# A change to a kernel

A Trainium2 kernel in raw Bass. Each change is traced through the code before it is run; then its result is given, and at the end why.

## The inputs

From the reference program:

~~~python
D_MODEL = 2048
BATCH = 1
SEQ = 256
DEPTH = 1
DEC_BATCH = 8
DEC_SEQ = 4
PAST_LEN = 1024
PAGE_SIZE = 128
A_HEADS = 8
A_DQK = 128
A_DV = 256
A_QK_W = A_HEADS * A_DQK
A_V_W = A_HEADS * A_DV
A_CHUNK = 64
GATE_CAP = 15.0
B_HEADS = 16
B_Q_LORA = 512
B_KV_LORA = 512
B_NOPE = 128
B_ROPE = 64
B_QK = B_NOPE + B_ROPE
B_V = 128
ROPE_THETA = 10000.0
Q_BLOCK = 128
ATTN_SCALE = B_QK ** -0.5
D_FF = 5632
CONV_W = 3
EPS = 1e-6
IN_SPLITS = (A_QK_W, A_QK_W, A_V_W, A_V_W, A_HEADS, A_HEADS, B_Q_LORA, B_KV_LORA, B_ROPE, D_MODEL, D_MODEL)
D_IN = sum(IN_SPLITS)
kernel_name = 'hybrid_mlstm_mla_convffn_step'
~~~

The reference program's inputs, by name, type and shape:

~~~text
x_prompt: float32 [1, 256, 2048]
x_sample: float32 [8, 4, 2048]
cache_kv_latent: float32 [1, 80, 128, 512]
cache_k_rope: float32 [1, 80, 128, 64]
state_mlstm_C: float32 [1, 8, 8, 128, 256]
state_mlstm_n: float32 [1, 8, 8, 128]
state_mlstm_m: float32 [1, 8, 8]
state_conv: float32 [1, 8, 2, 11264]
page_table: int32 [8, 8]
g_attn_norm: float32 [1, 2048]
w_in: float32 [1, 2048, 11344]
b_gates: float32 [1, 16]
g_q_a: float32 [1, 512]
w_uq: float32 [1, 512, 16, 192]
g_qk_nope_q: float32 [1, 128]
g_qk_rope_q: float32 [1, 32]
g_kv_a: float32 [1, 512]
w_uk: float32 [1, 512, 16, 128]
w_uv: float32 [1, 512, 16, 128]
g_qk_nope_k: float32 [1, 128]
g_qk_rope_k: float32 [1, 32]
g_mlstm_out: float32 [1, 2048]
w_branch_a: float32 [1, 2048, 2048]
w_branch_b: float32 [1, 2048, 2048]
w_out: float32 [1, 2048, 2048]
g_ffn_norm: float32 [1, 2048]
w_up: float32 [1, 2048, 11264]
w_conv: float32 [1, 3, 11264]
b_conv: float32 [1, 11264]
w_down: float32 [1, 5632, 2048]
~~~

## The kernel

This version passes the check below. Parts that the changes do not touch are left out, as marked.

~~~python
from contextlib import ExitStack
import math
import numpy as np
import concourse.bass as bass
from concourse import mybir
F32 = mybir.dt.float32
F32R = mybir.dt.float32r
I32 = mybir.dt.int32
ALU = mybir.AluOpType
ACT = mybir.ActivationFunctionType
AX = mybir.AxisListType
P = 128
D = 2048
KC = D // P
S_P, NB, S_S = 256, 8, 4
N_S = NB * S_S
T = S_P + N_S
TILES = [(0, 128), (128, 128), (256, 32)]
# ... lines 19 to 22 left out
BH, QL, KVL, NOPE, ROPE, BV = 16, 512, 512, 128, 64, 128
# ... lines 24 to 27 left out
FF = 5632
FC = FF // P
CW = 3
# ... lines 31 to 34 left out
GRP = FC // 2
KD = GRP // 2
class At:
    def __init__(self, c, step=0, i=None):
        self.c, self.step, self.i = c, step, i
    def __add__(self, k):
        return At(self.c + k, self.step, self.i)
    def __sub__(self, k):
        return self + (-k)
    def of(self, mul=1, add=0):
        if self.i is None:
            return self.c * mul + add
        return self.i * (self.step * mul) + (self.c * mul + add)
    def div(self, n, add=0, mul=1):
        if self.i is None:
            return (self.c // n + add) * mul
        return self.i * (self.step // n * mul) + (self.c // n + add) * mul
    def mod(self, n):
        return self.c % n
def need(eng, sem, value):
    if isinstance(value, int) and value < 1:
        return
    eng.wait_ge(sem, value)
class Own:
    def __init__(self, sem):
        self.sem, self.count = sem, At(0)
# ... lines 61 to 71 left out
    parts, at, n = [], {}, 0
# ... lines 73 to 78 left out
        at[name] = (n, a.shape[0], a.shape[1])
# ... lines 80 to 116 left out
    parts, at, n = [], {}, 0
    row = np.arange(P)
    put("cosT", np.concatenate([np.cos(ang.astype(np.float64))[:, t, row % half][:TILES[t][1]] for t in range(3)], 0).T)
    put("sinT", np.concatenate([np.sin(ang.astype(np.float64))[:, t, row % half][:TILES[t][1]] for t in range(3)], 0).T)
    frm, to = row[:, None], row[None, :]
# ... lines 122 to 124 left out
def build(nc, A, O):
    ctx = ExitStack()
    def sb(stack, name, shape, dt=F32):
        return stack.enter_context(nc.sbuf_tensor(name, shape, dt))
    def lasting(name):
        return ctx.enter_context(nc.semaphore(name))
    phase_sems = []
    def sem(name):
        phase_sems.append(nc.alloc_semaphore(name=name))
        return phase_sems[-1]
# ... lines 135 to 149 left out
    with ctx:
        bank = [ctx.enter_context(nc.psum_tensor(f"bank{i}", [P, 512], F32)) for i in range(8)]
# ... lines 152 to 156 left out
        XB, WB = 4 * KC * T, 8 * KC * P
# ... lines 158 to 162 left out
        def arena(name, shape, at, dt=F32):
            assert at + 4 * math.prod(shape[1:]) <= 2 * XB + 2 * WB
            return nc.alloc_sbuf_tensor_at(name, shape, dt, offset=ARENA + at)
        out_rows = arena("out_rows", [P, 30 * P], XB)
# ... lines 167 to 174 left out
        def C(name, rows=None):
            o, r, n = where[name]
            return cst[0:(rows or r), o:o + n]
        ident = C("ident")
# ... lines 179 to 184 left out
        def store(eng, dst, src, add=1):
# ... lines 186 to 200 left out
        z_free = [lasting(f"z_free{s}") for s in range(4)]
        def w_load(sp, n, view, col, width=P, k0=0, kc=KC):
# ... lines 203 to 251 left out
        BLK, XKEY = 3 * NOPE, 2 * NOPE
# ... lines 253 to 272 left out
        AT_Z = AT_X + 28 * (XKEY + 2 * HH)
# ... lines 274 to 278 left out
        def pair_of_blocks(buf, at, step=1):
            return buf[:, at * BLK:(at + 2 * step) * BLK].rearrange("p (c x w) -> p c x w", c=2, x=step)[:, :, 0, :]
        def uk_op(g, op, part, plain=False):
# ... lines 282 to 294 left out
        def uk_key(g, op, part, plain=False):
# ... lines 296 to 315 left out
        def page_load(sp, b, j, slot, free=None):
# ... lines 317 to 326 left out
        e_st = [lasting("e_st0"), lasting("e_st1")]
# ... lines 328 to 385 left out
        def norm(buf, src, nch, gain, psum, H=None, L=None):
# ... lines 387 to 396 left out
        with ExitStack() as heads:
# ... lines 398 to 494 left out
            with nc.Block() as blk:
# ... lines 496 to 580 left out
                def _(pe):
# ... lines 582 to 741 left out
                    for h in range(BH + 3):
# ... lines 743 to 747 left out
                        if h == 1:
                            pe.wait_ge(kg_d, 1)
                            for t, (t0, n) in enumerate(TILES):
                                tr = pe.transpose(bank[4][:, t0:t0 + n], krr2[0:n, t].rearrange("p a e -> p (a e)"), ident[0:n, 0:n])
# ... lines 752 to 755 left out
                            for a in range(2):
                                at = slice(a * ROPE, (a + 1) * ROPE)
# ... lines 758 to 763 left out
                        if h == 2:
                            pe.wait_ge(s_ev, 1)
                            pe.wait_ge(q_t2, PAIRS)
                            for t in range(2):
                                tr = pe.transpose(bank[6][:, t * P:(t + 1) * P], s_sb[:, t * P:(t + 1) * P], ident)
# ... lines 769 to 812 left out
                    def scores(p):
# ... lines 814 to 822 left out
                        for t, (c0, c1) in enumerate(((0, P), (P, 3 * P))):
# ... lines 824 to 826 left out
                            for a in range(2):
                                h = 2 * p + a
                                at = slice(a * ROPE, (a + 1) * ROPE)
# ... lines 830 to 832 left out
                    def turn_p(h):
# ... lines 834 to 837 left out
                        for d in range(3):
                            tr = pe.transpose(bank[6][:, d * P:(d + 1) * P], sm[:, h % 4, d * P:(d + 1) * P], ident)
                        tr.then_inc(e_t, 1)
                    def values(h):
# ... lines 842 to 846 left out
                        cols = slice(h * BV, (h + 1) * BV)
# ... lines 848 to 871 left out
                def _(act):
# ... lines 873 to 889 left out
                    def quarter_high(n, g):
# ... lines 891 to 894 left out
                        part = slice(g * 4 * P, (g + 1) * 4 * P)
# ... lines 896 to 910 left out
                    def uq_high(p):
# ... lines 912 to 915 left out
                        h_ = uq_part("hi", p)
# ... lines 917 to 1085 left out
                def _(pool):
                    pool.wait_ge(w_landed[1], 16)
                    for g in range(4):
                        part = slice(g * 4 * P, (g + 1) * 4 * P)
# ... lines 1090 to 1115 left out
                def _(dve):
# ... lines 1117 to 1151 left out
                    def uq_low(p):
                        dve.wait_ge(uq_hi, p + 1)
                        w_ = chunk_of(p, GW).rearrange("p k (a e) -> p k a e", a=2)
                        h_, l_ = uq_part("hi", p), uq_part("lo", p)
# ... lines 1156 to 1294 left out
        with ExitStack() as ph:
            NJ = NPG + 1
            HQ = BH * S_S
# ... lines 1298 to 1354 left out
            olat = sb(ph, "olat", [P, LC, BH, N_S])
# ... lines 1356 to 1370 left out
            MT = spare[0:AH, 992:992 + 2 * T].rearrange("p (x t) -> p x t", x=2)
# ... lines 1372 to 1412 left out
            with nc.Block() as blk:
# ... lines 1414 to 1499 left out
                def _(pe):
# ... lines 1501 to 1547 left out
                    def new_turned():
                        pe.transpose(bM[:, 0:N_S], krr2[0:N_S, 2].rearrange("p a e -> p (a e)"), ident[0:N_S, 0:N_S])
                        pe.wait_ge(f_cr, 1)
                        for k in range(LC):
                            tr = pe.transpose(bM[:, (k + 1) * N_S:(k + 2) * N_S], c_rows[:, k * P:(k + 1) * P], ident[0:N_S, 0:N_S])
# ... lines 1553 to 1573 left out
                    def gates(j):
# ... lines 1575 to 1587 left out
                        if j == 2:
                            pe.wait_ge(g_a, 1)
                            for t, (q0, n) in enumerate(TILES):
                                tr = pe.transpose(b6[0:AH, P + q0:P + q0 + n], ga[0:n, t, :], ident[0:n, 0:n])
                            tr.then_inc(g_pe, 1)
                        if j == 4:
                            pe.wait_ge(g_m, 1)
                            for x in range(2):
                                for t, (q0, n) in enumerate(TILES):
                                    tr = pe.transpose(b6[0:n, (3 * x + t) * AH:(3 * x + t + 1) * AH], MT[:, x, q0:q0 + n], ident[0:AH, 0:AH])
# ... lines 1598 to 1603 left out
                    def values(b, j0, j1, last=False):
# ... lines 1605 to 1608 left out
                        for j in range(j0, j1):
                            if j == NPG:
                                for x in range(2):
                                    half, cols = slice(x * HQ, (x + 1) * HQ), slice(x * 2 * P, (x + 1) * 2 * P)
# ... lines 1613 to 1705 left out
                    for i, ready in enumerate((f_hq, f_hq2)):
                        pe.wait_ge(ready, 1)
                        for j in range(2):
                            tr = pe.transpose(bank[3 * i][:, j * P:(j + 1) * P], ol[:, (2 * i + j) * P:(2 * i + j + 1) * P], ident)
# ... lines 1710 to 1969 left out
                def _(dve):
# ... lines 1971 to 2157 left out
                    def gates(j):
# ... lines 2159 to 2172 left out
                        if j == 2:
# ... lines 2174 to 2177 left out
                            for i in range(2):
                                src, dst = run_s[:, i % 2], run_s[:, 1 - i % 2]
                                dve.tensor_tensor(dst[:, :, 2:], src[:, :, 2:], src[:, :, 1 - i:5 - i], ALU.max)
                                for s in range(4 * i, 4 * i + 4):
                                    src, dst = run[:, s % 2], run[:, 1 - s % 2]
# ... lines 2183 to 2283 left out
        N_A = N0 + 6 * AH
        GATES = 8
# ... lines 2286 to 2291 stand in the diff
        late = nc.sbuf_base - 4 * (KC - GATES) * T
        assert 8 * T + 48 * P <= 4 * (KC - GATES) * T
        DVE_ = DV + 1
        with ExitStack() as ph:
            qT_ = nc.alloc_sbuf_tensor_at("qT_m", [P, 2, T], F32, offset=late)
            kT_ = nc.alloc_sbuf_tensor_at("kT_m", [P, 2, 3 * P], F32, offset=late + 8 * T)
            vT_ = nc.alloc_sbuf_tensor_at("vT_m", [P, 2, 3 * P], F32, offset=late + 8 * T + 24 * P)
# ... lines 2299 to 2316 left out
            names = ("t kw vc0 vc1 qk w ex sc qm km num ds dn rd hn sq rt r2 hs ht y H L cp cpe cs csu nc ncp nall one fin").split()
            H = {x: sem("h_" + x) for x in names}
# ... lines 2319 to 2363 left out
            def heads_tensor(pe):
                def step(h, j):
                    a = h.mod(2)
                    if j == 0:
                        read_out(pe, h, 2)
                        need(pe, H["csu"], h.of(NB))
                        for t in range(3):
                            tr = pe.transpose(bank[4][:, t * P:(t + 1) * P], kT_[:, a, t * P:(t + 1) * P], ident)
                        tr.then_inc(H["t"], 1)
                        for t in range(3):
                            tr = pe.transpose(bank[5][:, t * P:(t + 1) * P], vT_[:, 0, t * P:(t + 1) * P], ident)
                        tr.then_inc(H["t"], 1)
                    if j == 1:
                        pe.wait_ge(H["kw"], h.of(3, 3))
                        read_out(pe, h, 3)
                        for t in range(3):
                            tr = pe.transpose(bank[4][:, t * P:(t + 1) * P], vT_[:, 1, t * P:(t + 1) * P], ident)
# ... lines 2381 to 2410 left out
                    if j >= 4:
# ... lines 2412 to 2418 left out
                        for g in range(4):
                            at = slice(g * N_S, (g + 1) * N_S)
# ... lines 2421 to 2435 left out
            def heads_scalar(act):
# ... lines 2437 to 2459 left out
                def step(h, j):
# ... lines 2461 to 2483 left out
                    if j == 3:
# ... lines 2485 to 2492 left out
                        act.activation(n_all[:, bass.ds(h.of(), 1)], Cp[:, a, DV:], ACT.Copy).then_inc(H["nall"], 1)
                    if j == 5:
                        act.wait_ge(H["csu"], h.of(NB, NB))
                        act.dma_start(O["mlstm_C_s"][0][:, bass.ds(h.of(), 1)].rearrange("b o d v -> d (b o) v"), Cs[:, a, :, 0:DV]).then_inc(c_out[a], 16)
                def heads_(h, n, blocks, chain):
                    for j in range(steps(h)):
                        if blocks:
                            if not (h.i is None and h.c == 0 and j < 2):
                                split_hi(act, n + (j + 1))
                            if h.i is None and h.c == AH:
                                act.wait_ge(w_done, N_A + j + 1)
                                act.activation(hT[:, j, :], bank[(N_A + j) % 4][:, 0:T], ACT.Sigmoid).then_inc(z_free[(N_A + j) % 4], 1)
# ... lines 2505 to 2512 left out
            def heads_gpsimd(pool):
# ... lines 2514 to 2522 left out
                        pool.tensor_tensor(km[:], kw[:, 2, :].unsqueeze(1).broadcast_to([P, 2, DQK]),
                                           C("row_of").unsqueeze(2).broadcast_to([P, 2, DQK]), ALU.mult).then_inc(H["km"], 1)
# ... lines 2525 to 2530 stand in the diff
                    a = h.mod(2)
                    col = bass.ds(h.of(), 1)
                    if j == 0:
# ... lines 2534 to 2536 left out
                        for t in range(3):
                            dve.tensor_scalar(kw[:, t, :], bank[4][:, t * P:(t + 1) * P], gwk[:, t, col], None, ALU.mult).then_inc(H["kw"], 1)
                        dve.wait_ge(c_in[a], h.div(2, 1, 16))
                        dve.tensor_copy(Cs[:, a, :, DV:].rearrange("p b o -> p (b o)"), nT[:, :, col].rearrange("p b o -> p (b o)")).then_inc(H["nc"], 1)
                    if j == 1:
                        dve.wait_ge(nm_in[a], h.div(2, 1, 16))
                        need(dve, H["sc"], h.of(2))
                        nm_ = nmb[:, a, :]
                        dve.scalar_tensor_tensor(W[:, 0:S_P], nm_[:, 0:S_P], ga[:, 0, col], seen_t, ALU.add, ALU.min).then_inc(H["w"], 1)
                        dve.scalar_tensor_tensor(W[:, S_P:3 * P], nm_[:, P:S_P], ga[:, 1, col], seen_t[:, 0:P], ALU.add, ALU.min).then_inc(H["w"], 1)
                        dve.scalar_tensor_tensor(W[0:N_S, 3 * P:], nm_[0:N_S, S_P:T], ga[0:N_S, 2, col], seen_t_s, ALU.add, ALU.min).then_inc(H["w"], 1)
# ... lines 2548 to 2553 left out
                    if j == 2:
                        dve.wait_ge(H["ds"], h.of(1, 1))
# ... lines 2556 to 2558 left out
                        for t in range(3):
                            dve.tensor_scalar(dn[:, t:t + 1], srcs[t][:, DV:DVE_], -1.0, gem[:, t, col], ALU.mult, ALU.max).then_inc(H["dn"], 1)
# ... lines 2561 to 2573 left out
                    if j == 3:
# ... lines 2575 to 2580 left out
                        for c in range(2):
                            dve.wait_ge(H["H"], h.of(2, c + 1))
                            at = bass.ds(h.of(2, c), 1)
                            dve.tensor_tensor(haL[:, at, :].rearrange("p o t -> p (o t)"), yh[:, c, :],
                                              haH[:, at, :].rearrange("p o t -> p (o t)").bitcast(F32), ALU.subtract).then_inc(H["L"], 1)
                    if j >= 4:
                        dve.wait_ge(H["cs"], h.of(2, j - 3))
                        for g in range(4):
                            b = 4 * (j - 4) + g
                            c_ = Cs[:, a, b, :]
                            dve.scalar_tensor_tensor(c_, c_, decb[:, b, col], bank[4 + g][:, 0:DVE_], ALU.mult, ALU.add).then_inc(H["csu"], 1)
                    if j == 5:
                        dve.wait_ge(H["csu"], h.of(NB, NB))
                        dve.tensor_copy(n_all[:, AH:].rearrange("p (b h) -> p b h", h=AH)[:, :, col].rearrange("p b o -> p (b o)"),
# ... lines 2595 to 2613 left out
        N_O = N_B + 2 * KC
        N_U = N_O + KC
        def chunk(t, c):
            return t[:, bass.ds(c.of(), 1), :].rearrange("p o t -> p (o t)")
        def out_load(sp, c, m):
            w_load(sp, c + (N_O + m), wo_v, c.of(P, m * P))
        def chunk_loop(eng, body, n, per):
# ... lines 2621 to 2626 stand in the diff
        hbL = nc.alloc_sbuf_tensor_at("hbL", [P, BH, T], F32R, offset=nc.sbuf_base - 4 * BH * T)
        sg = sb(hbs, "sg", [P, 2, T])
# ... lines 2629 to 2637 left out
                body(At(0, 2, i))
        def b_bodies(eng, body):
# ... lines 2640 to 2645 stand in the diff
                sp.wait_ge(cp_out[a], 8 * AH + 16)
            for s in range(2):
                sp.wait_ge(e_st[s], 16 * (BH // 4 + 1 - s))
            sp.dma_start(hb[:, :, 0:S_P], hb_dram).then_inc(hb_in, 16)
# ... lines 2650 to 2658 stand in the diff
            for i in range(GATES):
                n = At(N_A + GATES + i)
# ... lines 2661 to 2672 left out
        def branch_scalar(act):
            for i in range(GATES):
                split_hi(act, At(N_A + GATES + i + 1))
                for j, q0, q1 in HB_PIECES:
                    if j == i:
                        act.wait_ge(hb_in, 32)
                        act.activation(hbH[:, q0:q1, :], hb[:, q0:q1, :], ACT.Copy).then_inc(hb_h, 1)
            def gate(n, m):
                act.wait_ge(w_done, n.of(1, 1))
                act.activation(sg[:, m // 2, :], bank[n.mod(4)][:, 0:T], ACT.Sigmoid).then_inc(z_free[n.mod(4)], 1)
# ... lines 2683 to 2704 left out
        def branch_vector(dve):
            for i in range(GATES):
                n = At(N_A + GATES + i)
                split_lo(dve, n + 1)
                for j, (p, q0, q1) in enumerate(HB_PIECES):
                    if p == i:
                        dve.wait_ge(hb_h, j + 1)
                        dve.tensor_tensor(hbL[:, q0:q1, :], hb[:, q0:q1, :], hbH[:, q0:q1, :].bitcast(F32), ALU.subtract).then_inc(hb_l, 1)
                dve.wait_ge(w_done, n.of(1, 1))
                dve.tensor_tensor(hT[:, i, :], bank[n.mod(4)][:, 0:T], hT[:, i, :], ALU.mult).then_inc(z_free[n.mod(4)], 1)
            def pair_a(c):
                for m in range(4):
                    split_lo(dve, at_a(c, m + 1))
                    if m % 2:
                        z, g = at_a(c, m - 1), at_a(c, m)
                        dve.wait_ge(z_free[g.mod(4)], g.div(4, 1))
                        dve.tensor_tensor(chunk(hT, c + m // 2), bank[z.mod(4)][:, 0:T], sg[:, m // 2, :], ALU.mult).then_inc(z_free[z.mod(4)], 1)
            a_bodies(dve, pair_a)
            def low(q):
                dve.wait_ge(b_h, q.of(1, 1))
                dve.tensor_tensor(chunk(haL, q), chunk(hT, q), chunk(haH, q).bitcast(F32), ALU.subtract).then_inc(b_l, 1)
            def pair_b(c):
                for m in range(4):
                    split_lo(dve, at_b(c, m + 1))
                    if m % 2:
                        z, g = at_b(c, m - 1), at_b(c, m)
                        dve.wait_ge(z_free[g.mod(4)], g.div(4, 1))
                        dve.tensor_tensor(br[:, m // 2, :], bank[z.mod(4)][:, 0:T], sg[:, m // 2, :], ALU.mult).then_inc(z_free[z.mod(4)], 1)
                        dve.wait_ge(z_free[z.mod(4)], z.div(4, 1))
                        h_ = chunk(hT, c + m // 2)
                        dve.tensor_tensor(h_, h_, br[:, m // 2, :], ALU.add).then_inc(b_a, 1)
# ... lines 2736 to 2738 left out
            low(At(KC - 1))
        hbs.close()
# ... lines 2741 to 2756 stand in the diff
        cc = sb(ctx, "cc", [P, 2, 2, EXT])
        sqs = nc.alloc_sbuf_tensor_at("sqs", [P, 3, T], F32, offset=nc.sbuf_base - 16 * EXT)
        acc = sqs[:, 2, :]
# ... lines 2760 to 2773 stand in the diff
            return t[:, 2 + S_P:2 + S_P + NB * width].rearrange("p (b s) -> p b s", b=NB)
        def up_at(g, j, m):
            return At(N_U + PER_G * g + 2 * j.c + m, 2 * j.step, j.i)
        def down_at(g, c, m):
            return At(N_U + PER_G * g + 2 * GRP + 2 * c.c + m, 2 * c.step, c.i)
        def up_count(g, j, m):
            return At(2 * GRP * g + 2 * j.c + m, 2 * j.step, j.i)
        def conv_row(g, j, m):
            return j.of(1, g * GRP + m // 2 + m % 2 * FC)
        def up_load(sp, g, j, m):
            w_load(sp, up_at(g, j, m), up_v, j.of(P, (g * GRP + m // 2) * P + m % 2 * FF))
        def down_load(sp, g, c, m):
            w_load(sp, down_at(g, c, m), down_v, c.of(P, m // 2 * P), k0=g * GRP + m % 2 * KD, kc=KD)
        def up_bodies(eng, body):
# ... lines 2788 to 2790 left out
            with eng.Fori(KC // 2, GRP // 2 - 1) as i:
                body(At(0, 2, i), True)
            body(At(GRP - 2), True)
# ... lines 2794 to 2799 left out
        def last_up(j, m):
            return m >= 2 and j.i is None and j.c == GRP - 2
        def act_chunk(j, beyond, dst, ext):
            return chunk(ext, j - KC) if beyond else chunk(dst, j)
        def y_batch(c):
            return At(c.c // 2, c.step // 2, c.i)
        with nc.Block() as blk:
            @blk.sync
# ... lines 2808 to 2819 stand in the diff
                        sp.dma_start(xq[32 * q:32 * q + 32, c % 4, :].rearrange("i (b j) -> i b j", j=32), x_quads[:, :, part]).then_inc(xb_in[c % 4], 16)
                for c in range(KC):
# ... lines 2822 to 2825 left out
                    if c == 0:
                        sp.wait_ge(b_l, KC)
# ... lines 2828 to 2843 stand in the diff
                            if j.i is None and j.c == GRP - 2:
                                down_load(sp, g, At(0), m)
# ... lines 2846 to 2848 left out
                    def down(c):
                        for m in range(4):
                            if c.i is not None or c.c < KC - 2:
# ... lines 2852 to 2882 stand in the diff
                    out = bank[n.mod(4)][:, 0:T]
                    for k in range(KC):
                        pe.wait_ge(n_L, k + 1)
                        hi = ws["hi"][:, n.mod(2), k * P:(k + 1) * P]
# ... lines 2887 to 2913 stand in the diff
                            n = up_at(g, j, m)
                            if g == 0 and m == 0 and j.i is None and j.c == 0:
# ... lines 2916 to 2919 left out
                    def down(c):
                        start = c.i is None and c.c == 0
                        for m in range(4):
                            n = down_at(g, c, m)
                            k0 = m % 2 * KD
                            def ready(k):
                                if start and m == 0 and k == 0:
                                    pe.wait_ge(u_L, GRP * g + KD)
                                if start and m == 1 and k == KD - 1:
                                    pe.wait_ge(u_L, GRP * (g + 1))
                                elif start and m == 1 and k == 0:
# ... lines 2931 to 2947 stand in the diff
                    else:
# ... lines 2949 to 2963 stand in the diff
                    act.activation(xnH[:, c, :], hT[:, c, :], ACT.Copy, scale=vec[:, G_FFN + c:G_FFN + c + 1]).then_inc(n_H, 1)
                    need(act, n_acc, c - 1)
                    act.activation(sqs[:, c % 2, :], hT[:, c, :], ACT.Square).then_inc(n_sq, 1)
                for c in range(KC):
                    split_hi(act, At(N_O + c + 1))
                    if c == 0:
                        act.wait_ge(b_l, KC)
# ... lines 2971 to 2979 stand in the diff
                act.activation(rb[:], bank[7][:, 0:T], ACT.Sqrt, scale=1.0 / D, bias=eps).then_inc(n_rt, 1)
                for g in range(2):
                    def up(j, beyond=False):
                        for m in range(4):
                            n, u = up_at(g, j, m), up_count(g, j, m)
                            kind, a = m % 2, m // 2
                            split_hi(act, n + 2, kc=KD if last_up(j, m) else KC)
                            act.wait_ge(z_free[n.mod(4)], n.div(4, 1))
                            act.wait_ge(u_prev, u.of(1, 1))
                            k = At(GRP * g + j.c + a, j.step, j.i)
                            need(act, u_a, k.of(2, -2))
                            row = bass.ds(conv_row(g, j, m), 1)
                            w2 = cv[:, row, 2 * NB + 2:2 * NB + 3].rearrange("p o r -> p (o r)")
                            bias = cv[:, row, CR - 1:CR].rearrange("p o r -> p (o r)")
                            act.activation(cc[:, kind, a, 0:CE], e[:, kind, a, 2:], ACT.Identity, scale=w2, bias=bias).then_inc(u_id, 1)
                            if m % 2:
                                act.wait_ge(u_cv, u.of(2))
                                act.activation(sg_u[:, a, :], cc[:, 0, a, 0:CE], ACT.Sigmoid).then_inc(u_sg, 1)
# ... lines 2998 to 3039 stand in the diff
                heads_gpsimd(pool)
                pool.wait_ge(b_l, KC)
                pool.memset(e[:], 0.0).then_inc(u_zero, 1)
                for c in range(KC):
# ... lines 3044 to 3046 left out
                    else:
# ... lines 3048 to 3054 stand in the diff
                            n, u = up_at(g, j, m), up_count(g, j, m)
                            kind, a = m % 2, m // 2
                            row = cv[:, bass.ds(conv_row(g, j, m), 1), :].rearrange("p o r -> p (o r)")
                            prev = row[:, 0:2 * NB].rearrange("p (b s) -> p b s", b=NB)
                            es = samples(e[:, kind, a])
                            need(pool, u_cv, u.of(2, -6))
                            need(pool, u_new, u.of(1, -3))
# ... lines 3062 to 3077 stand in the diff
                branch_vector(dve)
                dve.wait_ge(b_l, KC)
                def added(c):
                    n = At(N_O + c)
                    if c >= 2:
                        before = At(N_O + c - 2)
                        dve.wait_ge(z_free[before.mod(4)], before.div(4, 1))
# ... lines 3085 to 3088 left out
                    dve.tensor_tensor(hT[:, c, :], bank[n.mod(4)][:, 0:T], xb[:, c % 2, :], ALU.add).then_inc(z_free[n.mod(4)], 1)
                def low(c):
# ... lines 3091 to 3102 stand in the diff
                dve.wait_ge(n_rt, 1)
                dve.reciprocal(rb[:], rb[:]).then_inc(n_r, 1)
                dve.wait_ge(u_zero, 1)
                dve.wait_ge(n_r, 1)
                for g in range(2):
                    def up(j, beyond=False):
                        for m in range(4):
                            n, u = up_at(g, j, m), up_count(g, j, m)
                            kind, a = m % 2, m // 2
                            dve.wait_ge(w_done, n.of(1, 1))
                            need(dve, u_new, u.of(1, -3))
                            z = bank[n.mod(4)]
                            dve.tensor_tensor(e[:, kind, a, 2:2 + S_P], z[:, 0:S_P], rb[:, 0:S_P], ALU.mult)
                            dve.tensor_tensor(samples(e[:, kind, a])[:, :, 2:], z[:, S_P:T].rearrange("p (b s) -> p b s", b=NB),
                                              rb[:, S_P:].rearrange("p (b s) -> p b s", b=NB), ALU.mult).then_inc(z_free[n.mod(4)], 1)
                            split_lo(dve, n + 2, kc=KD if last_up(j, m) else KC)
                            row = bass.ds(conv_row(g, j, m), 1)
                            c_ = cc[:, kind, a, 0:CE]
                            dve.wait_ge(z_free[n.mod(4)], n.div(4, 1))
                            dve.wait_ge(u_id, u.of(1, 1))
                            for s in range(2):
                                tap_ = cv[:, row, 2 * NB + 1 - s:2 * NB + 2 - s].rearrange("p o r -> p (o r)")
                                dve.scalar_tensor_tensor(c_, e[:, kind, a, 1 - s:1 - s + CE], tap_, c_, ALU.mult, ALU.add).then_inc(u_cv, 1)
                                dve.wait_ge(u_cv, u.of(2, s + 1))
                            if m % 2:
                                k = At(GRP * g + j.c + a, j.step, j.i)
# ... lines 3129 to 3139 left out
                    def down(c):
                        for m in range(4):
                            n = down_at(g, c, m)
# ... lines 3143 to 3155 stand in the diff
    "kv_latent_p": (1, 1, S_P, KVL), "k_rope_p": (1, 1, S_P, ROPE),
    "mlstm_C_p": (1, 1, AH, DQK, DV), "mlstm_n_p": (1, 1, AH, DQK), "mlstm_m_p": (1, 1, AH),
    "conv_p": (1, 1, CW - 1, 2 * FF),
    "kv_latent_s": (1, NB, S_S, KVL), "k_rope_s": (1, NB, S_S, ROPE),
    "mlstm_C_s": (1, NB, AH, DQK, DV), "mlstm_n_s": (1, NB, AH, DQK), "mlstm_m_s": (1, NB, AH),
    "conv_s": (1, NB, CW - 1, 2 * FF),
}
def kernel(**inputs):
# ... lines 3164 to 3167 left out
    for name, value in inputs.items():
        a = np.ascontiguousarray(value)
        arrays[f"in_{name}_dram"] = a
        ins[name] = nc.dram_tensor(f"in_{name}_dram", a.shape, mybir.dt.from_np(a.dtype), kind="ExternalInput").ap()
    for i, (name, shape) in enumerate(OUTPUTS.items()):
        outs[name] = nc.dram_tensor(f"out_{i}_dram", shape, F32, kind="ExternalOutput").ap()
# ... lines 3174 to 3176 left out
~~~

## The check

Each version is built for the chip and then run in the instruction-level simulator with its race detector on. The run must end, and the outputs must be finite and agree with the reference within bounds. A version can fail by a data race, a semaphore race, a deadlock, NaN or inf, wrong values, a read of memory that it has not written, or a refusal by the build. The simulator fills memory that was never written with NaN and refuses most reads of bytes that still belong to an earlier tile. The race detector takes semaphore waits and drains, with what follows from them, as order. Queue order serves between TensorE's matmuls and transposes, except in the row-tile case below; on another engine it does not order a compute instruction's write after an earlier compute instruction's read, whatever the distance. It also counts as data races, when nothing orders them, two engines on one PSUM bank and 32-partition quadrant, reads included; two matmuls from different row tiles of one tiling mode into one bank and quadrant; and two Pool instructions in which different Q7 cores both read or both write the same 16 partitions, the cores being counted from each operand's start partition. A wait on an engine's compute instruction covers its earlier compute instructions. Most reads of SBUF or PSUM bytes last written under another tensor's name are refused, padding included.

## Change 1, to the kernel above

~~~diff
--- before.py
+++ after.py
@@ -2286,6 +2286,8 @@
         def a_load(sp, i):
             c, gate = (i, True) if i < GATES else (i - GATES, False) if i < 2 * GATES else (i // 2, i % 2 == 1)
             w_load(sp, At(N_A + i), w_in_v if gate else wa_v, c * P + (O_GA if gate else 0))
+        rin = nc.alloc_sbuf_tensor_at("rin", [P, 2 * FC, 32], F32, offset=(nc.sbuf_usable_end - 4 * 2 * FC * 32) // 32 * 32)
+        rin_zero, rin_in = sem("rin_zero"), sem("rin_in")
         haH = sb(ctx, "haH", [P, KC, T], F32R)
         haL = sb(ctx, "haL", [P, KC, T], F32R)
         hT = sb(ctx, "hT", [P, KC, T])
@@ -2525,6 +2527,7 @@
                 def heads_(h, n, blocks, chain):
                     if chain:
                         step(h - 1, 0)
+                pool.memset(rin[:], 0.0).then_inc(rin_zero, 1)
                 head_pairs(pool, heads_)
             def heads_vector(dve):
                 def step(h, j):
@@ -2621,6 +2624,7 @@
             with eng.Fori(0, n // per - 1) as i:
                 body(At(0, per, i))
             body(At(n - per))
+        CR = 2 * NB + CW + 1
         hbs = ctx.enter_context(ExitStack())
         hbH = sb(hbs, "hbH", [P, BH, T], F32R)
         hb = sb(hbs, "hb", [P, BH, T])
@@ -2640,6 +2644,9 @@
             body(At(0))
             with eng.Fori(1, KC // 2) as i:
                 body(At(0, 2, i))
+        state_q = A["state_conv"][0].rearrange("b r (k q j) -> q (b r) k j", q=4, j=32)
+        taps_q = A["w_conv"][0].rearrange("r (k q j) -> q r k j", q=4, j=32)
+        bias_q = A["b_conv"].rearrange("r (k q j) -> q r k j", q=4, j=32)
         def branch_sync(sp):
             for a in range(2):
                 sp.wait_ge(c_out[a], 8 * AH)
@@ -2650,9 +2657,17 @@
             sp.dma_start(hb[:, :, S_P:], hbs_dram).then_inc(hb_in, 16)
             for i in range(GATES + 4, 2 * KC):
                 a_load(sp, i)
+            def conv_quadrant(q):
+                at = 32 * q
+                sp.dma_start(rin[at:at + 2 * NB], state_q[q]).then_inc(rin_in, 16)
+                sp.dma_start(rin[at + 2 * NB:at + 2 * NB + CW], taps_q[q]).then_inc(rin_in, 16)
+                sp.dma_start(rin[at + CR - 1:at + CR], bias_q[q]).then_inc(rin_in, 16)
+            sp.wait_ge(rin_zero, 1)
             for c in range(KC):
                 for m in range(2):
                     w_load(sp, At(N_B + 2 * c + m), w_in_v if m else wb_v, c * P + (O_GB if m else 0))
+                if c % 3 == 1 and c < 12:
+                    conv_quadrant(c // 3)
             for m in range(4):
                 out_load(sp, At(0), m)
         def branch_tensor(pe):
@@ -2741,16 +2756,16 @@
         def attention_ready(pe, c, k):
             if c == 0 and k in (0, KC - 2, KC - 1):
                 pe.wait_ge(b_l, max(k, KC - 3) + 1)
-        CR = 2 * NB + CW + 1
-        QF = 2 * FC // 8
+        CQ = 2 * FC // 4
         EXT = 2 + S_P + NB * (2 + S_S)
         CE = EXT - 2
         NX = GRP - KC
         PER_G = 2 * GRP + 2 * KC
-        cv = sb(ctx, "cv", [P, 2 * FC, CR + 2])
+        RW = 32
+        CV_TOP = (nc.sbuf_usable_end - 8 * 2 * FC * RW) // 32 * 32
+        cv = nc.alloc_sbuf_tensor_at("cv", [P, 2 * FC, RW], F32, offset=CV_TOP)
         axH = sb(ctx, "axH", [P, NX, T], F32R)
         axL = sb(ctx, "axL", [P, NX, T], F32R)
-        rin = nc.alloc_sbuf_tensor_at("rin", [CR, 2, QF * P], F32, offset=nc.sbuf_base - 8 * NX * T)
         xb = sb(ctx, "xb", [P, 2, T])
         xq = sb(ctx, "xq", [P, 4, T])
         e = sb(ctx, "e", [P, 2, 2, EXT])
@@ -2760,14 +2775,19 @@
         sg_u = sb(ctx, "sg_f", [P, 2, CE])
         a32 = sb(ctx, "a32", [P, 2, T])
         rb = sb(ctx, "rb_f", [P, T])
-        cvo, yb, yl = out_rows[:, 0:18 * P].rearrange("p (r m) -> p r m", m=P), out_rows[:, 18 * P:24 * P], out_rows[:, 24 * P:30 * P]
-        yb, yl = (b.rearrange("p (t m) -> p t m", t=3) for b in (yb, yl))
-        rin_in, r_t, r_ev = [sem("rin_in0"), sem("rin_in1")], sem("r_t"), sem("r_ev")
+        assert nc.sbuf_base <= CV_TOP
+        yq = out_rows[:, 0:2 * T].rearrange("p (a t) -> p a t", a=2)
+        yl = out_rows[:, 24 * P:30 * P].rearrange("p (t m) -> p t m", t=3)
+        r_ev = sem("r_ev")
         xb_in, xb_t = [sem(f"xb_in{s}") for s in range(4)], sem("xb_t")
         n_H, n_L, n_sq, n_acc, n_sum, n_rt, n_r = (sem("fn_" + x) for x in ("H", "L", "sq", "acc", "sum", "rt", "r"))
         (u_zero, u_prev, u_new, u_id, u_cv, u_sg, u_g, u_a, u_H, u_L) = (
             sem("u_" + x) for x in ("zero", "prev", "new", "id", "cv", "sg_u", "g", "a", "H", "L"))
-        c_t, c_ev, cvs_out, y_t, y_ev, y_out, y_last, y_mid = (sem(x) for x in ("cv_t", "cv_ev", "cv_out", "y_t", "y_ev", "y_out", "y_last", "y_mid"))
+        c_ev, cvs_out, yl_t, y_last, y_mid = (sem(x) for x in ("cv_ev", "cv_out", "yl_t", "y_last", "y_mid"))
+        y_t, y_out = [sem("y_t0"), sem("y_t1")], [sem("y_out0"), sem("y_out1")]
+        y_pq = O["y_prompt"][0].rearrange("(b i) d -> i b d", i=32)
+        conv_s = O["conv_s"][0].rearrange("b r (k q j) -> q (b r) k j", q=4, j=32)
+        conv_p = O["conv_p"][0, 0].rearrange("r (k q j) -> q r k j", q=4, j=32)
         y_p = O["y_prompt"][0].rearrange("(t p) d -> p t d", p=P)
         y_s = O["y_sample"].rearrange("b s d -> (b s) d")
         def samples(t, width=2 + S_S):
@@ -2808,12 +2828,6 @@
             def _(sp):
                 heads_sync(sp)
                 branch_sync(sp)
-                def rows(q):
-                    need(sp, r_t, q - 1)
-                    cols = slice(q * QF * P, (q + 1) * QF * P)
-                    sp.dma_start(rin[0:2 * NB, q % 2, :], A["state_conv"][0].rearrange("b r f -> (b r) f")[:, cols]).then_inc(rin_in[q % 2], 16)
-                    sp.dma_start(rin[2 * NB:2 * NB + CW, q % 2, :], A["w_conv"][0][:, cols]).then_inc(rin_in[q % 2], 16)
-                    sp.dma_start(rin[CR - 1:CR, q % 2, :], A["b_conv"][:, cols]).then_inc(rin_in[q % 2], 16)
                 def x_quadrants(c):
                     for q in range(4):
                         part = slice(c * P + 32 * q, c * P + 32 * q + 32)
@@ -2828,16 +2842,11 @@
                         sp.wait_ge(w_done, N_O)
                         x_quadrants(0)
                         x_quadrants(1)
-                        rows(0)
-                        rows(1)
                         x_quadrants(2)
                         x_quadrants(3)
                     if c and c + 3 < KC:
                         sp.wait_ge(xb_t, c)
                         x_quadrants(c + 3)
-                    if c in (5, 8, 11):
-                        rows(c // 3 * 2)
-                        rows(c // 3 * 2 + 1)
                 for g in range(2):
                     def up(j, beyond=False):
                         for m in range(4):
@@ -2852,31 +2861,32 @@
                                 down_load(sp, g, c + 2, m)
                             elif g == 0:
                                 up_load(sp, 1, At(0), m)
+                        if g and (c.i is not None or c.c < KC - 2):
+                            for a in range(2):
+                                turned = c.div(2, 1)
+                                places = [bass.ds(c.of(P, a * P + 32 * q), 32) for q in range(4)]
+                                sp.wait_ge(y_t[a], turned)
+                                for q, cols in enumerate(places):
+                                    at = slice(32 * q, 32 * q + 32)
+                                    sp.dma_start(y_pq[:, :, cols], yq[at, a, 0:S_P].rearrange("i (b j) -> i b j", j=32)).then_inc(y_out[a], 16)
+                                    sp.dma_start(y_s[:, cols], yq[at, a, S_P:]).then_inc(y_out[a], 16)
                     down_bodies(sp, down)
                 for t, s in ((0, y_last), (1, y_mid), (2, y_last)):
                     n = TILES[t][1]
                     cols = slice((KC - 2) * P, KC * P)
                     sp.wait_ge(s, 1 + t // 2)
                     store(sp, y_s[:, cols] if t == 2 else y_p[:, t, cols], yl[0:n, t, :])
-                sp.wait_ge(y_out, 48 * (KC // 2 - 1))
-                sp.wait_ge(cvs_out, 16 * 5)
+                for a in range(2):
+                    sp.wait_ge(y_out[a], 128 * (KC // 2 - 1))
+                sp.wait_ge(cvs_out, 16 * 8)
                 all_stored(sp)
             @blk.tensor
             def _(pe):
                 heads_tensor(pe)
                 branch_tensor(pe)
-                def rows(q):
-                    pe.wait_ge(rin_in[q % 2], 48 * (q // 2 + 1))
-                    need(pe, r_ev, q - 3)
-                    for k in range(QF):
-                        tr = pe.transpose(bank[4 + q % 4][:, k * CR:(k + 1) * CR], rin[:, q % 2, k * P:(k + 1) * P], ident[0:CR, 0:CR])
-                    tr.then_inc(r_t, 1)
                 for c in range(KC):
                     n = At(N_O + c)
                     block(pe, n, n, lambda k: haH[:, k, :], lambda k: haL[:, k, :], ready=lambda k: attention_ready(pe, c, k))
-                    if c in (3, 6, 9, 12):
-                        rows(c // 3 * 2 - 2)
-                        rows(c // 3 * 2 - 1)
                 def first_block(n):
                     need(pe, w_hi, n.of(1, 1))
                     need(pe, z_free[n.mod(4)], n.div(4))
@@ -2887,27 +2897,17 @@
                         pe.matmul(out, hi, xnH[:, k, :], start=k == 0, stop=False)
                         pe.matmul(out, hi, xnL[:, k, :], start=False, stop=False)
                     pe.wait_ge(n_acc, KC)
-                    pe.wait_ge(r_ev, 8)
                     pe.matmul(bank[7][:, 0:T], ones, acc, start=True, stop=True).then_inc(n_sum, 1)
                     need(pe, w_lo, n.of(1, 1))
                     for k in range(KC):
                         lo = ws["lo"][:, n.mod(2), k * P:(k + 1) * P]
                         mm = pe.matmul(out, lo, xnH[:, k, :], start=False, stop=k == KC - 1)
                     mm.then_inc(w_done, 1)
-                def conv_rows(i):
-                    for r in range(4 * i, min(4 * i + 4, 18)):
-                        col = r if r < 2 * NB else CR + r - 2 * NB
-                        tr = pe.transpose(bank[4 + i % 4][0:2 * FC, r % 4 * P:(r % 4 + 1) * P], cv[:, :, col], ident)
-                    tr.then_inc(c_t, 1)
-                def y_turned(c, last=False):
-                    k = y_batch(c)
-                    pe.wait_ge(c_ev, 5)
-                    need(pe, y_ev, k.of(3, -3))
+                def last_turned():
                     for t, (q0, n) in enumerate(TILES):
                         for a in range(2):
-                            src = hT[:, bass.ds(c.of(1, a - 2), 1), q0:q0 + n].rearrange("p o t -> p (o t)")
-                            tr = pe.transpose(bank[4 + t][0:n, a * P:(a + 1) * P], src, ident)
-                        tr.then_inc(y_t, 1)
+                            tr = pe.transpose(bank[4 + t][0:n, a * P:(a + 1) * P], hT[:, KC - 2 + a, q0:q0 + n], ident)
+                        tr.then_inc(yl_t, 1)
                 for g in range(2):
                     def up(j, beyond=False):
                         for m in range(4):
@@ -2931,17 +2931,6 @@
                                     pe.wait_ge(u_L, GRP * (g + 1) - 1)
                             block(pe, n, n, lambda k: haH[:, k0 + k, :] if k0 + k < KC else axH[:, k0 + k - KC, :],
                                   lambda k: haL[:, k0 + k, :] if k0 + k < KC else axL[:, k0 + k - KC, :], kc=KD, ready=ready)
-                            if g and start and m == 1:
-                                pe.wait_ge(u_new, 4 * GRP)
-                                for i in range(4):
-                                    conv_rows(i)
-                            if g and start and m == 3:
-                                pe.wait_ge(c_ev, 1)
-                                conv_rows(4)
-                            if g and not start and m == 0:
-                                before = n - 1
-                                pe.wait_ge(z_free[before.mod(4)], before.div(4, 1))
-                                y_turned(c)
                     if g:
                         for c in range(0, KC, 2):
                             down(At(c))
@@ -2949,15 +2938,11 @@
                         down_bodies(pe, down)
                 end = down_at(1, At(KC - 2), 3)
                 pe.wait_ge(z_free[end.mod(4)], end.div(4, 1))
-                y_turned(At(KC))
+                last_turned()
             @blk.scalar
             def _(act):
                 heads_scalar(act)
                 branch_scalar(act)
-                def rows(q):
-                    act.wait_ge(r_t, q + 1)
-                    act.activation(cv[:, q * QF:(q + 1) * QF, 0:CR], bank[4 + q % 4][:, 0:QF * CR].rearrange("p (k r) -> p k r", r=CR),
-                                   ACT.Copy).then_inc(r_ev, 1)
                 def high(c):
                     n = At(N_O + c)
                     act.wait_ge(z_free[n.mod(4)], n.div(4, 1))
@@ -2971,9 +2956,6 @@
                         act.activation(a32[:, 0, 0:1], eps, ACT.Sqrt)
                     if c:
                         high(c - 1)
-                    if c in (5, 8, 11, 14):
-                        rows(c // 3 * 2 - 2)
-                        rows(c // 3 * 2 - 1)
                 high(KC - 1)
                 split_hi(act, At(N_U + 1))
                 act.wait_ge(n_sum, 1)
@@ -2998,42 +2980,22 @@
                                 act.wait_ge(u_a, k.of(2, 2))
                                 act.activation(act_chunk(j + a, beyond, haH, axH), a32[:, a, :], ACT.Copy).then_inc(u_H, 1)
                     up_bodies(act, up)
-                    def conv_out(i):
-                        w = 4 if i < 4 else 2
-                        act.wait_ge(c_t, i + 1)
-                        act.activation(cvo[0:2 * FC, 4 * i:4 * i + w, :], bank[4 + i % 4][0:2 * FC, 0:w * P].rearrange("p (r m) -> p r m", m=P),
-                                       ACT.Copy).then_inc(c_ev, 1)
-                    def y_rows(c):
-                        k = y_batch(c)
-                        need(act, y_out, k.of(48, -48))
-                        for t in range(3):
-                            n = TILES[t][1]
-                            act.wait_ge(y_t, k.of(3, t - 2))
-                            act.activation(yb[0:n, t, :], bank[4 + t][0:n, 0:2 * P], ACT.Copy).then_inc(y_ev, 1)
-                        cols = bass.ds(c.of(P, -2 * P), 2 * P)
-                        for t in range(3):
-                            n = TILES[t][1]
-                            act.wait_ge(y_ev, k.of(3, t - 2))
-                            act.dma_start(y_s[:, cols] if t == 2 else y_p[:, t, cols], yb[0:n, t, :]).then_inc(y_out, 16)
+                    def conv_out(q):
+                        act.wait_ge(c_ev, 4)
+                        act.dma_start(conv_s[q], rin[32 * q:32 * q + 2 * NB]).then_inc(cvs_out, 16)
+                        act.dma_start(conv_p[q], rin[32 * q + CR:32 * q + CR + 2]).then_inc(cvs_out, 16)
                     def down(c):
                         for m in range(4):
                             n = down_at(g, c, m)
                             last = m >= 2 and c.i is None and c.c == KC - 2
                             if not (last and g == 1):
                                 split_hi(act, n + 2, kc=KC if last else KD)
-                            start = c.i is None and c.c == 0
-                            if g and start and m == 1:
-                                for i in range(4):
-                                    conv_out(i)
-                            if g and start and m == 3:
-                                conv_out(4)
-                            if g and not start and m == 0:
-                                y_rows(c)
+                            if g and c.i is None and c.c == 2:
+                                conv_out(m)
                     down_bodies(act, down)
-                k = 3 * (KC // 2 - 1)
                 for t in (0, 2):
                     n = TILES[t][1]
-                    act.wait_ge(y_t, k + t + 1)
+                    act.wait_ge(yl_t, t + 1)
                     act.activation(yl[0:n, t, :], bank[4 + t][0:n, 0:2 * P], ACT.Copy).then_inc(y_last, 1)
             @blk.gpsimd
             def _(pool):
@@ -3048,7 +3010,7 @@
                         pool.wait_ge(n_acc, c)
                         pool.tensor_tensor(acc, acc, sqs[:, c % 2, :], ALU.add).then_inc(n_acc, 1)
                 pool.wait_ge(u_zero, 1)
-                pool.wait_ge(r_ev, 8)
+                pool.wait_ge(r_ev, 4)
                 for g in range(2):
                     def up(j, beyond=False):
                         for m in range(4):
@@ -3062,16 +3024,9 @@
                             pool.tensor_copy(es[:, :, 0:2], prev).then_inc(u_prev, 1)
                             pool.wait_ge(u_prev, u.of(1, 1))
                             pool.wait_ge(z_free[n.mod(4)], n.div(4, 1))
-                            pool.tensor_copy(row[:, CR:], e[:, kind, a, S_P:S_P + 2])
+                            pool.tensor_copy(row[:, CR:CR + 2], e[:, kind, a, S_P:S_P + 2])
                             pool.tensor_copy(prev, es[:, :, S_S:]).then_inc(u_new, 1)
                     up_bodies(pool, up)
-                conv_s = O["conv_s"][0].rearrange("b r (k f) -> k (b r) f", f=P)
-                conv_p = O["conv_p"][0, 0].rearrange("r (k f) -> k r f", f=P)
-                for i in range(4):
-                    pool.wait_ge(c_ev, i + 1)
-                    pool.dma_start(conv_s[:, 4 * i:4 * i + 4, :], cvo[0:2 * FC, 4 * i:4 * i + 4, :]).then_inc(cvs_out, 16)
-                pool.wait_ge(c_ev, 5)
-                pool.dma_start(conv_p, cvo[0:2 * FC, 16:18, :]).then_inc(cvs_out, 16)
             @blk.vector
             def _(dve):
                 heads_vector(dve)
@@ -3091,12 +3046,18 @@
                     dve.wait_ge(n_H, c + 1)
                     dve.scalar_tensor_tensor(xnL[:, c, :], hT[:, c, :], vec[:, G_FFN + c:G_FFN + c + 1], xnH[:, c, :].bitcast(F32),
                                              ALU.mult, ALU.subtract).then_inc(n_L, 1)
+                def rows(i):
+                    dve.wait_ge(rin_in, 16 * 12)
+                    part = slice(i * CQ, (i + 1) * CQ)
+                    dve.transpose(cv[:, part].rearrange("p k r -> p (k r)"), rin[:, part].rearrange("p k j -> p (k j)")).then_inc(r_ev, 1)
                 for c in range(KC):
                     if c:
                         added(c - 1)
                     split_lo(dve, At(N_O + c + 1))
                     if c:
                         low(c - 1)
+                    if c in (3, 6, 9, 12):
+                        rows(c // 3 - 1)
                 added(KC - 1)
                 low(KC - 1)
                 split_lo(dve, At(N_U + 1))
@@ -3143,13 +3104,20 @@
                             last = m >= 2 and c.i is None and c.c == KC - 2
                             dve.wait_ge(w_done, n.of(1, 1))
                             h_ = chunk(hT, c + m // 2)
+                            if g and m % 2 and (c.i is not None or c.c < KC - 2):
+                                need(dve, y_out[m // 2], c.div(2, 0, 128))
                             dve.tensor_tensor(h_, h_, bank[n.mod(4)][:, 0:T], ALU.add).then_inc(z_free[n.mod(4)], 1)
                             dve.wait_ge(z_free[n.mod(4)], n.div(4, 1))
                             if not (last and g == 1):
                                 split_lo(dve, n + 2, kc=KC if last else KD)
+                            if g and m % 2 and (c.i is not None or c.c < KC - 2):
+                                dve.transpose(yq[:, m // 2, :], h_).then_inc(y_t[m // 2], 1)
+                            if g and c.i is None and c.c == 0:
+                                dve.wait_ge(u_new, 4 * GRP)
+                                part = slice(m * CQ, (m + 1) * CQ)
+                                dve.transpose(rin[:, part].rearrange("p k j -> p (k j)"), cv[:, part].rearrange("p k r -> p (k r)")).then_inc(c_ev, 1)
                     down_bodies(dve, down)
-                k = 3 * (KC // 2 - 1)
-                dve.wait_ge(y_t, k + 2)
+                dve.wait_ge(yl_t, 2)
                 dve.tensor_copy(yl[:, 1, :], bank[5][:, 0:2 * P]).then_inc(y_mid, 1)
 OUTPUTS = {
     "y_prompt": (1, S_P, D), "y_sample": (NB, S_S, D),
~~~

### Trace

1. The hunks, in diff order.
- `rin` becomes [128, 88, 32] F32 at the top of SBUF, with new semaphores `rin_zero` and `rin_in`.
- Pool memsets `rin` before `head_pairs`.
- `CR` moves up. DRAM views `state_q`, `taps_q`, `bias_q` appear.
- `branch_sync` waits `rin_zero` and issues `conv_quadrant` at c = 1, 4, 7, 10.
- `cv` becomes [128, 88, 32] at `CV_TOP` and leaves the stack. The old `rin` overlay, `cvo` and `yb` go, `yq` is new in `out_rows` and `yl` stays there.
- New or re-formed semaphores: `yl_t`, two `y_t`, two `y_out`.
- SP loses `rows` and gains the y stores. PE loses `rows`, `conv_rows`, `y_turned`. ACT loses its evacuations in `rows`, `conv_out` and `y_rows` and gains `conv_out` DMAs.
- Pool waits `r_ev` 4 instead of 8 and loses the conv DMAs.
- DVE gains three transposes: `rows`, y into `yq`, and `cv` back into `rin`.

2. Addresses. `rin` takes 88·32·4 = 11264 bytes. `cv` starts 22528 bytes below the usable end and takes 11264, so it ends where `rin` begins. Both sizes are multiples of 32, so the rounding removes the same remainder and they do not overlap. `assert nc.sbuf_base <= CV_TOP` guards the FFN stack. The listed FFN tensors total 13824 + 2304 + 4608 + 4896 + 4896 + 2432 + 2304 + 1152 = 36416 bytes. The branch stack's visible tensors are `hbH`, `hb`, `sg` and a `br` of about 2304, some 41472 bytes from the same base. That exceeds the FFN's end by about 5056, below the 11264 that `cv` leaves under `rin`. The heads stack is left out, so its clearance from `rin` cannot be totalled.

3. Could `cv` overwrite branch data that is still being read? `rows` runs on DVE from c = 3 of the output projection, after `dve.wait_ge(b_l, KC)` and after its waits on `w_done` in `added`, which cover every branch block. PE readers of `hbH` and `hbL` have then finished. The `rin_in` wait also carries SP's earlier `c_out` waits. Closed.

4. Loading `rin`. `pool.memset(rin[:], 0.0).then_inc(rin_zero, 1)` precedes `sp.wait_ge(rin_zero, 1)`, which precedes all twelve DMAs. For q = 0 the partitions are 0–15, 16–18 and 19; for q = 3 they are 96–111, 112–114 and 115. c = 1, 4, 7, 10 gives q = 0, 1, 2, 3. DVE waits 16·12 = 192, the full count, so no partial completion can satisfy it; the Trainium skill's DMA page says only the full count means landed data. The views give `[16, 88, 32]`, `[3, 88, 32]` and `[1, 88, 32]`, matching the destinations. Partitions 20–31 of each quadrant hold zeros, under the name `rin`.

5. Does the block transpose give the right layout? The skill's VectorE page gives independently transposed 32×32 blocks. `rin[32q+r, k, j]` holds channel 128k + 32q + j of row r, so `cv[32q+j, k, r]` puts channel 128k + p on partition p. State is columns 0–15, taps 16–18, bias 19, which is what `2 * NB + 2` and `CR - 1` read. Four parts of 22 chunks cover 88, and columns 20–31 are written too.

6. Who orders readers of `cv`? Pool waits `r_ev` 4. ACT reads taps after `u_prev`, which Pool raises later. DVE reads taps after `u_id` from ACT. The chain covers all three engines.

7. Removed PE waits. `pe.wait_ge(r_ev, 8)` protected ACT's reads of the old row transposes in bank 7, which are gone. The earlier bank 7 readers are DVE state updates, and PE's `n_L` waits cover those. `last_turned` writes banks 4–6 after the final `z_free`, and evacuations wait `yl_t` 1, 2, 3. ACT and DVE touch separate banks. Closed.

8. The y transposes. At c = 0, m = 1, `need(dve, y_out[0], 0)` emits nothing. The add into `h_` raises `z_free`, DVE waits on it, then the transpose reads `h_`: the same-engine read is ordered by a semaphore. `yq` spans 288 columns, nine blocks. `yq[32q+i, a, 32b+j]` is token 32b+i, channel 32q+j, which agrees with `y_pq` for b below 8 and with `y_s` for block 8. `out_rows` columns 0–575 do not meet `yl` at 3072.

9. Counts. SP at c = 2 waits `y_t[a]` for 2, then issues eight DMAs, 128 increments. DVE at c = 4 waits 256 before rewriting `yq`. c = 12 is the last trip: 7 trips, 896, and the tail waits 128·7 = 896. No later DMA can join a count early, because it needs a later `y_t`, itself behind the DVE wait. Closed.

10. Can SP and DVE block each other? SP in trip c loads the four blocks of c + 2 before storing y of c. DVE needs that store at (c + 2, m = 1). The splits of (c + 2, 0) and (c + 2, 1) are in trip c, and (c + 2, 2) at m = 0, all before the wait. Even a single staging slot lets the load of (c + 2, 3) issue. No cycle.

11. Writing back the convolution state. DVE at g = 1, c = 0 waits `u_new` for 88; two groups of 11 bodies of four give 88. Pool raised it after both copies into `cv`. Is the write to `rin` ordered after the DVE's own early reads? Queue order would not serve, but `u_new` follows Pool's wait on `r_ev` 4. ACT waits `c_ev` 4 and sends partitions 32q to 32q+15 and 32q+20, 32q+21. Eight DMAs give 128, the tail's `16 * 8`.

12. `conv_out` needs a body with `c.i is None and c.c == 2`. The lines of `down_bodies` are left out. If c = 2 were only inside the loop, `cvs_out` would stay 0 and the tail would hang. The gap, lines 2794–2799, is six lines: room for a def, c = 0, c = 2, a loop with its body, and c = 14. That fits, but does not prove it.

13. Semaphore total: twelve names replaced by twelve. PSUM is not touched by Pool or DMA, and the 32-bit transposes use SBUF operands in multiples of 32. The early memset against the previous phase's outstanding stores rests on hidden lines.

14. Forecast: a pass. The riskiest new access is the rewrite of `rin` by DVE, closed by `dve.wait_ge(u_new, 4 * GRP)` with `pool.wait_ge(r_ev, 4)`. What remains is the hidden body for c = 2 and the heads' space.

Verdict before the run: it passes the check (chance of passing: 74 in 100).

### Result

The version failed with a data race.

~~~text
RaceCondition: Single-core race (core 0)
WRITE(rin_17411) without proper synchronization with prior op READ(olat) that updates e_st0 to 80, but this WRITE only waited on e_st0 >= 64. The prior op is SDMA packets on HWDGE queue of SP (qSPDynamicHW) engines 0,1,2,3,4,5,6,7,8,9,10,11,12,13,14,15 (#741 on engine 0).
Prior Instruction I-6791 :  SP DMACopy wait:S[f_hev]>=2 out=[dt.float32@hbs_scratch_set:[[512, 128], [1, 512]]] in=[dt.float32@olat_set+800:[[2048, 128], [1, 512]]] queue=qSPDynamicHW mode=Copy oob_is_err=True cce_op=AluOpType.bypass single_packet=False ant_dge_precooked=True  update:S[e_st0]+=16
Current Instruction I-28053 :  PL Memset out=[dt.float32@rin_17411_set:[[2816, 128], [1, 2816]]] mode=Const constant=0  update:S[rin_zero]++1
~~~

## Trying a fix

Step 13 left this open: the early memset against the previous phase's outstanding stores. The message is that case: SP's I-6791 reads `olat` and takes `e_st0` to 80, while Pool's memset of `rin` knows only 64. Pool must wait for 80 itself; SP's equal wait in `branch_sync` does not order Pool.

~~~diff
--- before.py
+++ after.py
@@ -2528,4 +2528,6 @@
                     if chain:
                         step(h - 1, 0)
+                for s in range(2):
+                    pool.wait_ge(e_st[s], 16 * (BH // 4 + 1 - s))
                 pool.memset(rin[:], 0.0).then_inc(rin_zero, 1)
                 head_pairs(pool, heads_)
~~~

The waits ask for 80 on `e_st0` and 64 on `e_st1`, the same totals that SP awaits in `branch_sync`, so the `olat` read has finished before the memset. The named DMA belongs to the earlier phase, so a cycle is unlikely. `cv` is already covered through SP and `rin_in`. What remains is another outstanding store under `rin` on a different semaphore, and the hidden body for c = 2. Chance of passing: 74 in 100.

The patched version passed the check.

The run confirms that the added waits clear the race, with no further fault and no hang; the patched version was not run on a chip. The wait on `e_st[0]` cures the fault. The message does not call for the one on `e_st[1]`. The try says that Pool must wait for 80 itself, which is too strict: a wait by Pool on a semaphore that another engine raises after its own wait for 80 would order the memset as well. The memset, and Pool's head work behind it, gives up its overlap with the store that takes `e_st0` to 80. No other printed place needs mending.

## Why change 1 failed

Before the change, `rin` was first written by the loads that SP issued in `rows`, after `branch_sync` had made SP itself wait on `e_st`, so those lines needed nothing more. The change moved the first write to Pool and ahead of that wait. The rule is the check's own; the Trainium skill's DMA page agrees in naming the completion semaphore as the ordering that a kernel author has. On a chip the memset could zero `olat` bytes before they are read, corrupting the sample rows of the attention output; not run there.

The trace in hindsight. Step 4 checked what follows the memset and never what precedes it. Step 13 did raise the place, "The early memset against the previous phase's outstanding stores rests on hidden lines", and left it there. Printed lines showed enough to pursue it. `olat` is allocated in the previous stack, `e_st` outlives it as a `lasting` semaphore, and `branch_sync` waits on `e_st` only after `heads_sync`, so a store that it counts could still be open when the heads began. The diff adds no wait on `e_st` before the memset. That `olat` reaches the top bytes is confirmed only by the message.

Step 3 asked only whether `cv` meets branch data, and step 2 weighed the addresses only against branch and FFN tensors and left the heads untotalled; neither looked at the preceding `ph` stack that holds `olat`. Step 14 was wrong to call the DVE rewrite of `rin` the riskiest new access, and its list of what remains dropped the open point of step 13, which was the one that failed. The two points that it did list, the hidden body for c = 2 and the heads' space, brought no fault in the patched version.

Step 3 also says that `rin_in` carries SP's earlier `c_out` waits, which is true, but those lie after the memset and do not protect it.

To carry over. When a buffer is given a new SBUF address or is first written earlier than before, check that the writing engine's waits, direct or through a semaphore that another engine raises after its own wait, cover every earlier DMA that may still be reading or writing those bytes; a completion wait on another engine that sends the writer no signal before the write does not order it.
